# A change to a kernel

A Trainium2 kernel in raw Bass. Each change is traced through the code before it is run; then its result is given, and at the end why.

## The inputs

From the reference program:

~~~python
D_MODEL = 1024
BATCH = 1
SEQ = 2048
DEPTH = 1
CHUNK = 64
SB_BLOCK = 128
PLE_DIM = 256
MIX_WIDTH = D_MODEL
SB_WIDTH = MIX_WIDTH // 2
ML_WIDTH = MIX_WIDTH - SB_WIDTH
SB_HEADS = 8
SB_HEAD_DIM = SB_WIDTH // SB_HEADS
ML_HEADS = 4
ML_HEAD_DIM = ML_WIDTH // ML_HEADS
CONV_K = 4
EPS = 1e-6
SPLIT_SIZES = (SB_WIDTH, SB_WIDTH, SB_WIDTH, SB_WIDTH, ML_WIDTH, ML_WIDTH, ML_WIDTH, ML_WIDTH, ML_WIDTH, ML_HEADS, ML_HEADS)
N_IN = 4 * SB_WIDTH + 5 * ML_WIDTH + 2 * ML_HEADS
kernel_name = 'hybrid_stickbreaking_mlstm_block'
_drawn_inputs = setup_inputs
def setup_inputs(seed: int = 0) -> dict:
    key = jax.random.key(seed)
    ks = jax.random.split(key, 15)
    nrm = jax.random.normal
    f32 = jnp.float32
    return {
        'x': nrm(ks[0], (BATCH, SEQ, D_MODEL), f32),
        'p': nrm(ks[1], (DEPTH, BATCH, SEQ, PLE_DIM), f32),
        'pre_norm_w': 1.0 + 0.05 * nrm(ks[2], (DEPTH, D_MODEL), f32),
        'w_in': nrm(ks[3], (DEPTH, D_MODEL, N_IN), f32) * D_MODEL ** -0.5,
        'ml_conv_w': nrm(ks[4], (DEPTH, CONV_K, 2 * ML_WIDTH), f32) * CONV_K ** -0.5,
        'ml_conv_b': 0.02 * nrm(ks[5], (DEPTH, 2 * ML_WIDTH), f32),
        'ml_i_bias': 0.1 * nrm(ks[6], (DEPTH, ML_HEADS), f32),
        'ml_f_bias': jnp.linspace(3.0, 6.0, ML_HEADS, dtype=f32)[None, :] + 0.01 * nrm(ks[7], (DEPTH, ML_HEADS), f32),
        'sb_norm_w': 1.0 + 0.05 * nrm(ks[8], (DEPTH, SB_WIDTH), f32),
        'ml_norm_w': 1.0 + 0.05 * nrm(ks[9], (DEPTH, ML_WIDTH), f32),
        'w_out': nrm(ks[10], (DEPTH, MIX_WIDTH, D_MODEL), f32) * MIX_WIDTH ** -0.5,
        'post_norm_w': 1.0 + 0.05 * nrm(ks[11], (DEPTH, D_MODEL), f32),
        'ple_w_up': nrm(ks[12], (DEPTH, PLE_DIM, D_MODEL), f32) * PLE_DIM ** -0.5,
        'ple_w_gate': nrm(ks[13], (DEPTH, D_MODEL, D_MODEL), f32) * D_MODEL ** -0.5,
        'ple_b_gate': 0.02 * nrm(ks[14], (DEPTH, D_MODEL), f32),
    }
def setup_inputs(seed=0):
    import zlib
    import numpy as np
    out = dict(_drawn_inputs(seed))
    spreads = {}
    factors = {'ml_conv_b': 5.754, 'ml_i_bias': 64.0, 'ple_b_gate': 22.889}
    for name, (base, spread) in spreads.items():
        noise = np.random.default_rng([zlib.crc32(name.encode()), seed]).standard_normal(out[name].shape)
        drawn = base * np.exp(spread * noise) if base else spread * noise
        out[name] = __import__('jax').numpy.asarray(drawn.astype(out[name].dtype))
    for name, factor in factors.items():
        out[name] = (out[name] * factor).astype(out[name].dtype)
    return out
~~~

## The kernel

This version passes the check below. Parts that the changes do not touch are left out, as marked.

~~~python
from contextlib import ExitStack
import concourse.bass as bass
import concourse.mybir as mybir
P = 128
F32 = mybir.dt.float32
F32R = mybir.dt.float32r
BF16 = mybir.dt.bfloat16
ALU = mybir.AluOpType
ACT = mybir.ActivationFunctionType
AX = mybir.AxisListType
SEQ, D_MODEL, PLE = 2048, 1024, 256
SB_WIDTH, ML_WIDTH = 512, 512
SB_HEADS, SB_DIM = 8, 64
ML_HEADS, ML_DIM = 4, 128
CONV_K = 4
EPS = 1e-6
SB_SCALE = SB_DIM ** -0.5
ML_SCALE = ML_DIM ** -0.5
TOK = SEQ // P
KT = D_MODEL // P
GROUP = 512
TG = SEQ // GROUP
BANKS = 4
GATES = 2 * ML_HEADS
GATE_COL = 4 * SB_WIDTH + 5 * ML_WIDTH
EARLY = (2, 0, 1, 4, 5)
LATE = (6, 3, 8, 7)
GROUPS = len(EARLY)
MASKED = -1e30
BIG = 2.0 ** 100
LN_MAX = 40.0
def until(engine, semaphore, count):
# ... lines 33 to 39 stand in the diff
        sems = []
        def sem(name):
            sems.append(ctx.enter_context(nc.semaphore(name)))
            return sems[-1]
        ident = sb("a_ident", [P, P])
        cw = sb("conv_w", [P, 2 * TG, CONV_K])
        cb = sb("conv_b", [P, 2 * TG])
        pre_w = sb("pre_w", [P, D_MODEL])
        minus_half = sb("a_minus_half", [P, 1])
        eps = sb("a_eps", [P, 1])
        x_in = [sb(f"x_in{i}", [P, D_MODEL]) for i in range(2)]
        xn = [sb(f"xn{i}", [P, D_MODEL]) for i in range(2)]
        mean_sq = sb("a_mean_sq", [P, 2])
        mean_eps = sb("a_mean_eps", [P, 2])
        rstd = sb("a_rstd", [P, 2])
        uT_hi = sb("uT_hi", [P, KT, SEQ], F32R)
        uT_lo = sb("uT_lo", [P, KT, SEQ], F32R)
        wg_raw = sb("wg_raw", [P, KT, GATES])
        wg_pair = sb("wg_pair", [P, KT, 2 * GATES], F32R)
        wg_hi = sb("wg_hi", [P, KT, 2 * GATES], F32R)
# ... lines 60 to 65 left out
        pt = [ctx.enter_context(nc.psum_tensor(f"a_pt{i}", [P, GROUP], F32)) for i in range(2)]
        po = [ctx.enter_context(nc.psum_tensor(f"a_po{i}", [P, GROUP], F32)) for i in range(BANKS)]
# ... lines 68 to 88 left out
        evacuated = [sem(f"evacuated{i}") for i in range(BANKS)]
# ... lines 90 to 131 left out
        block = ctx.enter_context(nc.Block())
        @block.gpsimd
        def _(pool):
# ... lines 135 to 137 left out
            nc.gpsimd.memset(wg_hi[:, :, GATES:].bitcast(F32), 0.0).then_inc(wg_zeroed, 1)
# ... lines 139 to 141 left out
            for n in range(4):
                ks = slice(n * KT // 4, (n + 1) * KT // 4)
                pool.dma_start(w_raw[:, ks, :], w_view[:, ks, EARLY[0] * GROUP:(EARLY[0] + 1) * GROUP]).then_inc(first_w_loaded[n], 16)
            with nc.allow_non_contiguous_dma("eight gate columns"):
                pool.dma_start(wg_raw[:], w_view[:, :, GATE_COL:GATE_COL + GATES]).then_inc(wg_loaded, 16)
# ... lines 147 to 154 left out
            for g, columns in enumerate(EARLY[1:] + LATE[:1]):
                pool.wait_ge(w_lo_done, (g + 1) * KT)
                pool.dma_start(w_raw[:], w_view[:, :, columns * GROUP:(columns + 1) * GROUP]).then_inc(w_loaded, 16)
        @block.sync
        def _(sp):
# ... lines 160 to 163 left out
            def store_qk(n, t, rows, cols):
                i = t % 2
                sp.wait_ge(staged_hi[i], 2 * n + (t // 2 + 1))
                sp.dma_start(qk_hi[rows, cols], stage_hi[i][:, 0:GROUP].bitcast(F32)).then_inc(stored_hi[i], 16)
                sp.wait_ge(evacuated[t], n + 2)
                sp.dma_start(qk_lo[rows, cols], stage_lo[i][:].bitcast(F32)).then_inc(stored_lo[i], 16)
            def store_v(m, t):
# ... lines 171 to 173 left out
                sp.dma_start(v_pair[:, rows, 0, :].rearrange("h p d -> p h d"),
                             stage_hi[i][:, 0:GROUP].bitcast(F32).rearrange("p (h d) -> p h d", h=SB_HEADS))\
                    .then_inc(stored_hi[i], 16)
                sp.wait_ge(evacuated[t], n + 2)
                sp.dma_start(v_pair[:, rows, 1, :].rearrange("h p d -> p h d"),
# ... lines 179 to 185 left out
            sp.dma_start(pre_w[:], pre_norm_w.broadcast_to([P, D_MODEL])).then_inc(consts_loaded, 16)
# ... lines 187 to 190 left out
                for j in range(CONV_K):
                    sp.dma_start(cw[:, :, j], conv_w[j, :].rearrange("(c p) -> p c", p=P)).then_inc(conv_w_loaded, 16)
                sp.dma_start(cb[:], conv_b.rearrange("a (c p) -> p (a c)", p=P)).then_inc(conv_w_loaded, 16)
            def store_u(tile):
                for part, uT in enumerate((uT_hi, uT_lo)):
                    sp.dma_start(u_pair[tile, :, part, :, :], uT[:, :, tile * P:(tile + 1) * P].bitcast(F32))\
                        .then_inc(u_stored, 16)
            for m in range(2 * TG):
                for t in range(TG):
                    store_qk(m + TG, t, slice(m * P, (m + 1) * P), slice(t * GROUP, (t + 1) * GROUP))
                    if t % 2:
                        store_u(2 * m + t // 2)
            for m in range(2 * TG):
# ... lines 204 to 218 stand in the diff
                i = j % 2
                act.wait_ge(x_loaded[i], 32 * q + (16 * (j // 2) + 16))
                act.wait_ge(u_lo_done, 8 * q + (2 * j + 2))
                nc.scalar.activation(xn[i][:], x_in[i][:], ACT.Square, scale=D_MODEL ** -0.5,
                                     accum_out=mean_sq[:, i:i + 1]).then_inc(mean_sq_done, 1)
            def high(q, j):
                for h in range(2):
                    act.wait_ge(xpose_done, 8 * q + (2 * j + h + 1))
                    nc.scalar.copy(uT_hi[:, 4 * h:4 * h + 4, bass.ds((4 * q + j) * P, P)],
                                   pt[h][:].rearrange("p (k t) -> p k t", k=4)).then_inc(u_hi_done, 1)
            def split(g, ks=range(KT)):
                if g > 0:
                    act.wait_ge(w_loaded, 16 * g)
                for k in ks:
# ... lines 233 to 238 left out
                    nc.scalar.copy(w_hi[:, k, :], w_raw[:, k, :]).then_inc(w_hi_done, 1)
            def evacuate_hi(g, scale):
                def tile(m, t):
                    act.wait_ge(out_ready, 4 * m + (16 * g + t + 2))
                    act.wait_ge(stored_hi[t % 2], 32 * m + 16 * (2 * TG * g + t // 2 + 1))
                    act.wait_ge(evacuated[(t + 2) % BANKS], m + (TG * g + (1 if t < 2 else 2)))
                    nc.scalar.mul(stage_hi[t % 2][:, 0:GROUP], po[t][:], scale).then_inc(staged_hi[t % 2], 1)
                return tile
            def evacuate_conv(g):
# ... lines 248 to 251 left out
                def tile(m, t):
                    act.wait_ge(out_ready, 4 * m + (16 * g + t + 2))
                    act.wait_ge(halo_done, TG * m + (TG * TG * (g - 3) + t + 1))
                    nc.scalar.copy(conv_in[t % 2][:, HALO:], po[t][:]).then_inc(evacuated[t], 1)
# ... lines 256 to 274 left out
            for g, evacuate in ((1, evacuate_hi(1, -SB_SCALE)),
                                (2, evacuate_hi(2, 1.0)), (3, evacuate_conv(3)), (4, evacuate_conv(4))):
                if g == 2:
                    act.wait_ge(wg_loaded, 16)
                    nc.scalar.copy(wg_pair[:, :, 0:GATES], wg_raw[:]).then_inc(wg_hi_done, 1)
                    nc.scalar.copy(wg_hi[:, :, 0:GATES], wg_raw[:]).then_inc(wg_hi_done, 1)
                whole_group(act.Fori, evacuate, lambda ks: split(g + 1, ks))
            for t in (1, 3):
                act.wait_ge(out_ready, 16 * GROUPS + (t + 2))
                act.wait_ge(w_lo_done, (GROUPS + 1) * KT)
                nc.scalar.copy(w_raw[0:2 * GATES, t, :], po[t][0:2 * GATES, :]).then_inc(evacuated[t], 1)
        @block.vector
        def _(dve):
            for s, count in ([(x_read, 1), (x_read, 1), (u_lo_done, 4), (w_used, KT - 1), (out_ready, 1),
                              (tap_done, 2 * CONV_K)] +
                             [(s, 1) for s in evacuated + staged] +
# ... lines 291 to 305 left out
            def split(g, ks=range(KT)):
                for k in ks:
                    dve.wait_ge(w_hi_done, KT * g + (k + 1))
                    nc.vector.tensor_tensor(w_lo[:, k, :], w_raw[:, k, :], w_hi[:, k, :].bitcast(F32),
                                            ALU.subtract).then_inc(w_lo_done, 1)
            def evacuate_lo(g, factor):
                def tile(m, t):
                    dve.wait_ge(staged_hi[t % 2], 2 * m + (2 * TG * g + t // 2 + 1))
                    dve.wait_ge(stored_lo[t % 2], 32 * m + 16 * (2 * TG * g + t // 2 + 1))
                    nc.vector.scalar_tensor_tensor(out=stage_lo[t % 2][:], in0=po[t][:], scalar=factor,
                                                   in1=stage_hi[t % 2][:, 0:GROUP].bitcast(F32), op0=ALU.mult,
                                                   op1=ALU.subtract).then_inc(evacuated[t], 1)
                return tile
            def convolve(g):
                def tile(m, t):
# ... lines 321 to 327 left out
                    dve.wait_ge(evacuated[t], m + (TG * g + 2))
# ... lines 329 to 354 left out
            for g, evacuate in ((1, evacuate_lo(1, -SB_SCALE)),
                                (2, evacuate_lo(2, 1.0)), (3, convolve(3)), (4, convolve(4))):
                if g == 2:
                    dve.wait_ge(wg_hi_done, 1)
                    nc.vector.tensor_tensor(wg_pair[:, :, GATES:], wg_raw[:], wg_pair[:, :, 0:GATES].bitcast(F32),
# ... lines 360 to 366 left out
            for t in (0, 2):
                dve.wait_ge(out_ready, 16 * GROUPS + (t + 2))
                dve.wait_ge(w_lo_done, (GROUPS + 1) * KT)
                nc.vector.tensor_copy(w_raw[0:2 * GATES, t, :], po[t][0:2 * GATES, :]).then_inc(evacuated[t], 1)
        @block.tensor
        def _(pe):
            PARTS = ((1, 0), (0, 1), (0, 0))
# ... lines 374 to 382 left out
            def first_tile(q, j):
                pe.wait_ge(evacuated[j], q + 1)
                pe.wait_ge(u_lo_done, 8 * q + (2 * j + 2 + 4))
                final = 4 * q + j == TOK - 1
                for k in range(KT):
                    pe.wait_ge(w_lo_done, k + 1)
                    for n, (w_part, u_part) in enumerate(PARTS):
# ... lines 390 to 402 left out
            def group(g):
                for m in range(TG):
                    for t in range(BANKS):
                        pe.wait_ge(evacuated[t], TG * g + (m + 1))
                        first, final = (m, t) == (0, 0), (m, t) == (TG - 1, BANKS - 1)
                        for k in range(KT):
                            if first:
                                pe.wait_ge(w_lo_done, KT * g + (k + 1))
                            for n, (w_part, u_part) in enumerate(PARTS):
# ... lines 412 to 416 left out
                                mm.then_inc(w_used, 1)
                        mm.then_inc(out_ready, 1)
            with pe.Fori(1, GROUPS) as g:
                group(g)
            pe.wait_ge(wg_lo_done, 1)
            pe.wait_ge(wg_hi_done, 2)
            pe.wait_ge(wg_zeroed, 1)
            for t in range(TG):
                pe.wait_ge(evacuated[t], TG * GROUPS + 1)
                for k in range(KT):
                    for n, (w, u) in enumerate(((wg_hi, uT_lo), (wg_pair, uT_hi))):
                        mm = pe.matmul(po[t][0:2 * GATES, :], w[:, k, :], u[:, k, t * GROUP:(t + 1) * GROUP],
                                       start=(k == 0 and n == 0), stop=(k == KT - 1 and n == 1))
                mm.then_inc(out_ready, 1)
# ... lines 431 to 437 stand in the diff
        def sem(name):
            return ctx.enter_context(nc.semaphore(name))
        def psum(name, shape):
            return ctx.enter_context(nc.psum_tensor(name, shape, F32))
        BUFS, YS, PARTS, QS, US = 12, 4, 3, 3, 3
        units, jobs, groups, starts, ends, heads = [], [], [], [], [], []
        for head in range(SB_HEADS):
            heads.append(len(units))
            for group in range(TG):
                starts.append(len(units))
                for c in reversed(range(group + 1)):
                    for r in range(4):
                        keys = (r + 1) * P if c == group else GROUP
                        units.append((head, len(groups), r, c * GROUP, keys, c == group, c == 0))
                        r0 = r if c == group else 0
                        jobs.append((head, 4 * c + r, r0 * P, c == group and r == 0, c == 0 and r == 3))
                ends.append(len(units) - 1)
                groups.append((head, group))
        UNITS = len(units)
        heads.append(UNITS)
# ... lines 458 to 462 left out
        H_LAG, V_LAG, R_LAG, W_LAG, O_LAG, Y_LAG = 10, 12, 13, 14, 15, 16
# ... lines 464 to 491 left out
        kst = [kst_or_w, sb("kst1", [P, SEQ], F32R)]
        qst_hi = [sb(f"qst_hi{s}", [P, GROUP], F32R) for s in range(QS)]
        qst_lo = [sb(f"qst_lo{s}", [P, GROUP], F32R) for s in range(QS)]
        v = [v_or_qk, sb("b_v1", [P, TOK, 2 * SB_DIM], F32R)]
        buf = [sb(f"b_buf{s}", [P, GROUP]) for s in range(BUFS)]
        carry = sb("b_carry", [P, 8])
        aT = [sb(f"b_aT{s}", [P, GROUP]) for s in range(2)]
        a_hi = [sb(f"b_a_hi{s}", [P, GROUP], F32R) for s in range(PARTS)]
        a_lo = [sb(f"b_a_lo{s}", [P, GROUP], F32R) for s in range(PARTS)]
        o_sb = [sb(f"b_o_sb{s}", [P, GROUP]) for s in range(2)]
        y_out = [sb(f"b_y_out{s}", [P, 4, SB_DIM]) for s in range(2)]
        u_in = [t.rearrange("p (a k t) -> p a k t", a=2, k=KT) for t in spare]
        p_out = [sb(f"b_p_out{s}", [P, GROUP]) for s in range(2)]
        ident = sb("b_ident", [P, P])
        ident_b = sb("b_ident_b", [P, P], BF16)
        future = sb("b_future", [P, P], BF16)
        zeroed = sem("b_zeroed")
        consts_ready = sem("b_consts_ready")
# ... lines 510 to 516 stand in the diff
        ln_done = sem("ln_done")
        ends_masked = sem("ends_masked")
        future_hidden = sem("future_hidden")
        sp_done = sem("sp_done")
        seed_done = sem("seed_done")
        log_done = sem("log_done")
        carried = sem("carried")
        turned_done = sem("turned_done")
        aT_done = sem("aT_done")
        hi_done = sem("a_hi_done")
        lo_done = sem("a_lo_done")
        av_done = sem("av_done")
        o_copied = sem("o_copied")
        o_turned = sem("o_turned")
        o_read = sem("o_read")
        y_stored = [sem(f"y_stored{s}") for s in range(2)]
        u_loaded = [sem(f"b_u_loaded{s}") for s in range(US)]
# ... lines 534 to 543 left out
        raw = w_raw[:].rearrange("p k n -> p (k n)").rearrange("p (k n) -> p k n", n=D_MODEL)
        w_out_raw = [raw[:, k % 4, :] for k in range(KT)]
        def load_q(sp, n):
            head, group = groups[n]
            rows, cols, s = (slice(head * SB_DIM, (head + 1) * SB_DIM), slice(group * GROUP, (group + 1) * GROUP),
                             n % QS)
            for tile, part in ((qst_hi, qk_hi), (qst_lo, qk_lo)):
                sp.dma_start(tile[s][0:SB_DIM, :].bitcast(F32), part[rows, cols]).then_inc(q_loaded[s], 16)
                sp.dma_start(tile[s][SB_DIM:, :].bitcast(F32), part[rows, cols]).then_inc(q_loaded[s], 16)
        def load_k(sp, head, cols, loaded):
            rows = slice(SB_WIDTH + head * SB_DIM, SB_WIDTH + (head + 1) * SB_DIM)
            sp.dma_start(kst[head % 2][0:SB_DIM, cols].bitcast(F32), qk_hi[rows, cols]).then_inc(loaded, 16)
            sp.dma_start(kst[head % 2][SB_DIM:, cols].bitcast(F32), qk_lo[rows, cols]).then_inc(loaded, 16)
        def load_v(sp, head, tiles, loaded):
            rows = v_pair[head:head + 1, tiles.start * P:tiles.stop * P, :, :]
            sp.dma_start(v[head % 2][:, tiles, :].bitcast(F32), rows.rearrange("a (j p) b d -> p (a j) (b d)", p=P))\
                .then_inc(loaded, 16)
        def load_u(sp, f):
            sp.dma_start(u_in[f % US][:].bitcast(F32), u_pair[f % TOK]).then_inc(u_loaded[f % US], 16)
        H = ML_HEADS
        R = H * TOK
        g = GateRows(nc, ctx)
# ... lines 566 to 571 left out
        block = ctx.enter_context(nc.Block())
        @block.gpsimd
        def _(pool):
            for s in ended:
# ... lines 576 to 591 left out
            def split(m):
                cols = slice(jobs[m][2], GROUP)
# ... lines 594 to 599 left out
            def mlstm_constants():
# ... lines 601 to 609 left out
                for part in range(M_PARTS):
                    if part:
                        pool.wait_ge(g.sel_ready, part)
                    nc.gpsimd.affine_select(out=ml.sel[:], in_=ml.sel[:], compare_op=ALU.not_equal, fill=1.0,
                                            base=-part * H, pattern=[[-1, H], [0, P]], channel_multiplier=1)\
# ... lines 615 to 627 left out
        def _(sp):
            def store_y(n):
                head, group = groups[n]
                sp.wait_ge(o_read, n + 1)
                sp.dma_start(y_rows[group * GROUP:(group + 1) * GROUP, head * SB_DIM:(head + 1) * SB_DIM]
# ... lines 633 to 637 left out
            def load_late_w(n):
                until(sp, late_w_lo_done, KT * (n - 1))
                cols = slice(LATE[n] * GROUP, (LATE[n] + 1) * GROUP)
                sp.dma_start(w_raw[:], w_view[:, :, cols]).then_inc(late_w_loaded, 16)
            def load_mlstm(c):
                sp.wait_ge(late_stored[0], 16 * ((len(LATE) - 1) * TOK // 2 + 1))
                sp.wait_ge(late_stored[1], 16 * ((len(LATE) - 1) * TOK // 2 + 1))
                rows = slice(c * P, (c + 1) * P)
# ... lines 646 to 650 left out
            def step(n):
                if n in late_start:
                    f = late_start.index(n)
                    if f > 0 and f + US - 1 < TILES:
                        sp.wait_ge(late_done, f)
                        load_u(sp, f + US - 1)
# ... lines 657 to 661 left out
                if n - 1 in heads[1:] and heads.index(n - 1) + 1 < SB_HEADS:
                    sp.wait_ge(y_done, n - 1)
                    load_k(sp, heads.index(n - 1) + 1, slice(0, SEQ), k_loaded[(heads.index(n - 1) + 1) % 2])
                if n - V_LAG - 1 in heads[1:] and heads.index(n - V_LAG - 1) + 1 < SB_HEADS:
                    head = heads.index(n - V_LAG - 1) + 1
                    sp.wait_ge(av_done, n - V_LAG - 1)
                    load_v(sp, head, slice(0, TOK), v_loaded[head % 2])
# ... lines 669 to 680 left out
                if n == heads[SB_HEADS - 1] + V_LAG + 2:
                    sp.wait_ge(av_done, heads[SB_HEADS - 1])
                    for c in range(2):
                        sp.dma_start(ml.qk[c], ml_t[:, c * P:(c + 1) * P].rearrange("(j p) t -> p j t", p=P))\
                            .then_inc(ml.qk_loaded[c], 16)
                for k in range(4, KT):
                    if n == LATE_STEPS + (k - 4) // 2 + 1:
                        sp.wait_ge(w_out_lo_done, k - 3)
                        load_w_out(k)
            def load_gates():
                sp.wait_ge(gates_stored, 16 * TG)
                rows = gates_t.rearrange("(g h) (c t) -> g (h c) t", g=4, t=P)
                sp.dma_start(g.f_row[:], rows[1]).then_inc(g.f_loaded, 16)
                sp.dma_start(g.carry_row[:], rows[3]).then_inc(g.f_loaded, 16)
                sp.dma_start(g.floor_row[:], rows[2]).then_inc(g.i_loaded, 16)
                with nc.allow_non_contiguous_dma("eight biases"):
                    for h in range(H):
                        sp.dma_start(g.bias[h * TOK:(h + 1) * TOK, 1:2], ml_f_bias[0:1, h:h + 1].broadcast_to([TOK, 1]))\
                            .then_inc(g.f_loaded, 16)
                    sp.dma_start(g.i_row[:], rows[0]).then_inc(g.i_loaded, 16)
# ... lines 701 to 711 stand in the diff
                    load_q(sp, 2)
                    load_gates()
                if n == 12:
                    load_k(sp, 1, slice(0, SEQ), k_loaded[1])
                if n == 16:
                    load_v(sp, 1, slice(0, TOK), v_loaded[1])
                if n == GATE_PE[2]:
                    sp.wait_ge(g.parts, 5)
                    sp.dma_start(neg_m_rows.rearrange("a r t -> r a t"), ml.neg_m_parts[:]).then_inc(ml.neg_m_stored, 16)
                    other_loads(sp)
                step(n)
            for s in range(2):
                sp.wait_ge(y_stored[s], 16 * len(groups) // 2)
                sp.wait_ge(late_stored[s], 16 * TILES // 2)
        @block.tensor
        def _(pe):
# ... lines 728 to 732 left out
                    else:
                        pe.wait_ge(aT_done if kind == "job" else o_read, n + 1)
            def turn(m):
                tile = m // 4 * 4
                r0, key, slot = jobs[m][2] // P, m % 4 * P, slot_of_job[m]
                pe.wait_ge(log_done, tile + 4)
                free_turned(slot)
                for r in range(r0, 4):
                    mm = pe.transpose(turned[slot % 2][:, r * P:(r + 1) * P], buf[(tile + r) % BUFS][:, key:key + P],
                                      ident[:])
                mm.then_inc(turned_done, 1)
            def score(u):
                head, group, r, key0, keys, first, last = units[u]
# ... lines 746 to 754 stand in the diff
                q = slice(r * P, (r + 1) * P)
                out, k = y[u % YS][:, 0:keys], kst[head % 2][:, key0:key0 + keys]
                pe.matmul(out, qst_lo[group % QS][:, q], k, start=True, stop=False)
                pe.matmul(out, qst_hi[group % QS][:, q], k, start=False, stop=True).then_inc(y_done, 1)
            def hide_future(u):
                keys, first = units[u][4:6]
                if first:
                    pe.wait_ge(e_done, u + 1)
                    pe.matmul(y[u % YS][:, keys - P:keys], ident_b[:], future[:], start=False, stop=True,
                              skip_group_check=True).then_inc(future_hidden, 1)
            def times_v(m):
                head, block_of_keys, col, first, last = jobs[m]
                if m == 0:
                    pe.wait_ge(v_start_loaded, 16)
                if m == starts[1] or m in heads[1:]:
                    pe.wait_ge(v_loaded[head % 2], 16 * (head // 2) + 16)
                if first:
                    until(pe, o_copied, passed(ends, m))
                pe.wait_ge(lo_done, m + 1)
                pair = v[head % 2][:, block_of_keys, :]
                pe.matmul(o[:, col:], pair, a_lo[m % PARTS][:, col:], start=first, stop=False)
                pe.matmul(o[:, col:], pair, a_hi[m % PARTS][:, col:], start=False, stop=last).then_inc(av_done, 1)
            def turn_o(m):
                if m in ends:
                    k = ends.index(m)
                    slot = slot_of_out[k]
                    pe.wait_ge(o_copied, k + 1)
                    free_turned(slot)
                    for r in range(4):
                        mm = pe.transpose(turned[slot % 2][:, r * P:(r + 1) * P], o_sb[k % 2][:, r * P:(r + 1) * P],
                                          ident[:])
                    mm.then_inc(o_turned, 1)
# ... lines 787 to 794 stand in the diff
                    if n > 0 and t == 0 and part == 0:
                        pe.wait_ge(late_w_lo_done, KT * (n - 1) + k + 1)
                    u_part, w = ((0, w_lo), (1, w_hi), (0, w_hi))[part]
                    mm = pe.matmul(late[:], u_in[f % US][:, u_part, k, :], w[:, k, :], start=(i == 0),
                                   stop=(i == PASSES - 1))
                    if t == TOK - 1 and part == 2 and k < KT - 1:
                        mm.then_inc(late_w_used, 1)
                    if i == PASSES - 1:
                        mm.then_inc(late_done, 1)
            def gates_turned(i):
                slot = slot_of_gate[i]
                bank = turned[slot % 2]
                free_turned(slot)
                if i == 0:
# ... lines 809 to 816 left out
                else:
                    pe.wait_ge(g.act, 6)
                    for n, t in enumerate((g.a_row, g.carry_row, g.floor_row, g.key_row)):
# ... lines 820 to 841 left out
        def _(act):
# ... lines 843 to 847 left out
            def weights(m):
                cols = slice(jobs[m][2], GROUP)
# ... lines 850 to 853 left out
            def log_one_plus_exp(u):
                keys, first = units[u][4:6]
                cols = slice(0, keys - 1 if first else keys)
# ... lines 857 to 872 left out
            def split_w(n):
                for late_n in range(1, len(LATE)):
                    for k in range(KT):
                        if n == split_step(late_n, k) + 1:
# ... lines 877 to 881 left out
                            nc.scalar.copy(w_hi[:, k, :], w_raw[:, k, :]).then_inc(late_w_hi_done, 1)
# ... lines 883 to 888 left out
            def gates_exp(n):
                if n == 21:
                    act.wait_ge(g.dve, 1)
                    nc.scalar.activation(g.sp_row[:], g.f_row[:], ACT.Exp).then_inc(g.act, 1)
                if n == 22:
                    act.wait_ge(g.act, 1)
                    nc.scalar.activation(g.sp_row[:], g.sp_row[:], ACT.Ln, bias=1.0).then_inc(g.act, 1)
                if n == 37:
                    act.wait_ge(g.dve, 11)
                    nc.scalar.activation(g.chunk_decay[:], g.chunk_decay[:], ACT.Exp).then_inc(g.act, 1)
                if n == 40:
                    act.wait_ge(g.dve, 12)
                    nc.scalar.activation(g.key_row[:], g.a_row[:], ACT.Exp, bias=g.m_col[:, 1:2]).then_inc(g.act, 1)
                if n == 41:
                    act.wait_ge(g.dve, 14)
                    nc.scalar.activation(g.carry_row[:], g.m_row[:], ACT.Exp, bias=g.m_col[:, 0:1], scale=-1.0)\
                        .then_inc(g.act, 1)
# ... lines 906 to 913 stand in the diff
                    carry_over(n - C_LAG)
                if has(n - R_LAG):
                    copy_o(n - R_LAG)
                if has(n - X_LAG):
                    weights(n - X_LAG)
                if has(n - E_LAG):
                    log_one_plus_exp(n - E_LAG)
                if n + 1 in late_start[1:]:
                    read_late(late_start.index(n + 1) - 1)
                split_w(n)
                gates_exp(n)
                for k in range(KT):
                    if n == LATE_STEPS + k // 2:
                        split_w_out(k)
        @block.vector
        def _(dve):
# ... lines 930 to 940 left out
            def softplus(u):
                keys, first = units[u][4:6]
                cols = slice(0, keys - 1 if first else keys)
# ... lines 944 to 964 left out
            def gates(n):
# ... lines 966 to 1022 left out
                if n in (41, 42, 43):
                    part = n - 41
                    if part:
                        dve.wait_ge(g.parts, 2 * part)
                    else:
                        dve.wait_ge(g.dve, 13)
                    nc.vector.tensor_copy(ml.neg_m_parts[:, part, :], ml.neg_m_row[:]).then_inc(g.parts, 1)
                    if part < M_PARTS - 1:
                        dve.wait_ge(g.parts, 2 * part + 1)
                        nc.vector.tensor_tensor(ml.neg_m_row[:], ml.neg_m_row[:], ml.neg_m_parts[:, part, :],
# ... lines 1033 to 1042 left out
            def split_w(n):
                for late_n in range(1, len(LATE)):
                    for k in range(KT):
                        if n == split_step(late_n, k) + 2:
                            dve.wait_ge(late_w_hi_done, KT * (late_n - 1) + k + 1)
                            nc.vector.tensor_tensor(w_lo[:, k, :], w_raw[:, k, :], w_hi[:, k, :].bitcast(F32),
# ... lines 1049 to 1068 left out
def split_weights(nc, tiles, raw, hi, lo, loaded, hi_done, lo_done):
    N = len(raw)
    every = range(len(tiles))
    def load(sp, ks=every):
        for k in ks:
            until(sp, lo_done, k - N + 1)
            sp.dma_start(raw[k % N][:, 0:D_MODEL], tiles[k]).then_inc(loaded[k % N], 16)
    def high(act, ks=every):
        for k in ks:
            act.wait_ge(loaded[k % N], 16 * (k // N + 1))
            nc.scalar.copy(hi[k], raw[k % N][:, 0:D_MODEL]).then_inc(hi_done, 1)
    def low(dve, ks=every):
        for k in ks:
            dve.wait_ge(hi_done, k + 1)
            nc.vector.tensor_tensor(lo[k], raw[k % N][:, 0:D_MODEL], hi[k].bitcast(F32), ALU.subtract)\
# ... lines 1084 to 1087 left out
M_PARTS = 3
class MlstmBuffers:
    def __init__(self, nc, ctx, qk_slots):
        def sb(name, shape, dt=F32):
            return ctx.enter_context(nc.sbuf_tensor(name, shape, dt))
# ... lines 1093 to 1101 left out
        self.neg_m = sb("c_neg_m", [M_PARTS * H, SEQ], BF16)
        self.neg_m_stored = ctx.enter_context(nc.semaphore("neg_m_stored"))
        self.neg_m_loaded = ctx.enter_context(nc.semaphore("neg_m_loaded"))
# ... lines 1105 to 1111 left out
        self.norm_w_loaded = ctx.enter_context(nc.semaphore("c_norm_w_loaded"))
        self.qk_loaded, self.v_loaded, self.gates_loaded = (
            [ctx.enter_context(nc.semaphore(f"{name}{s}")) for s in range(2)]
            for name in ("c_qk_loaded", "c_v_loaded", "c_gates_loaded"))
class GateRows:
    def __init__(self, nc, ctx):
        def row(name, shape):
            return ctx.enter_context(nc.sbuf_tensor(name, shape, F32))
        def sem(name):
            return ctx.enter_context(nc.semaphore(name))
# ... lines 1122 to 1150 left out
def mlstm_and_output_projection(nc, ml, x, w_hi, w_lo, post_norm_w, ml_t, proj_n, y_rows,
                                residual, ring, ring_loaded, ring_tiles, h_stored):
    with ExitStack() as ctx:
        def sb(name, shape, dt=F32):
            return ctx.enter_context(nc.sbuf_tensor(name, shape, dt))
        def sem(name):
            return ctx.enter_context(nc.semaphore(name))
        def psum(name, shape):
            return ctx.enter_context(nc.psum_tensor(name, shape, F32))
# ... lines 1160 to 1164 left out
        post_w = sb("c_post_w", [P, D_MODEL])
# ... lines 1166 to 1173 left out
        y_in = [sb(f"c_y_in{s}", [P, SB_WIDTH]) for s in range(2)]
        x_in = [sb(f"c_x{s}", [P, D_MODEL]) for s in range(2)]
        h_out = [sb(f"c_h{s}", [P, D_MODEL]) for s in range(2)]
# ... lines 1177 to 1181 left out
        y = [sb(f"c_y{s}", [P, D_MODEL]) for s in range(2)]
        squares = sb("c_squares", [P, D_MODEL])
# ... lines 1184 to 1225 left out
        block = ctx.enter_context(nc.Block())
# ... lines 1227 to 1238 left out
        def tile(c):
            return bass.ds(c * P, P) if not isinstance(c, int) else slice(c * P, (c + 1) * P)
        def at(c):
            return bass.ds(c, 1) if not isinstance(c, int) else slice(c, c + 1)
# ... lines 1243 to 1245 left out
        def _(sp):
            def step(c, s):
                if has(c, 0) and not (isinstance(c, int) and c < 2):
                    until(sp, update_done, 2 * c - 2)
                    src = ml_t[:, tile(c)].rearrange("(j p) t -> p j t", p=P)
# ... lines 1251 to 1259 left out
                if isinstance(c, int) and c == 1:
                    sp.dma_start(post_w[:], post_norm_w.broadcast_to([P, D_MODEL])).then_inc(post_w_loaded, 16)
# ... lines 1262 to 1273 left out
            def prefetch(slots):
                for n in slots:
                    sp.dma_start(ring[n][:, 0:D_MODEL], ring_tiles[n]).then_inc(ring_loaded[n], 16)
# ... lines 1277 to 1282 left out
        def _(pe):
# ... lines 1284 to 1331 left out
            def project(d, s, n):
                until(pe, yT_lo_done, 2 * d + 2)
                until(pe, out_read, 2 * d - 1 + n)
                for k in range(KT):
                    for j, (yT, w) in enumerate(((yT_lo, w_hi), (yT_hi, w_lo), (yT_hi, w_hi))):
# ... lines 1337 to 1358 left out
        def _(act):
# ... lines 1360 to 1392 left out
            def square(b, s):
                act.wait_ge(y_loaded[s], loads(b, s, 16))
                until(act, ss_done, 2 * b)
                nc.scalar.activation(squares[:, 0:SB_WIDTH], y_in[s][:],
                                     ACT.Square, scale=SB_DIM ** -0.5).then_inc(squares_done, 1)
                until(act, ml_y_done, b + 1)
                nc.scalar.activation(squares[:, SB_WIDTH:], num[:, :, 0:ML_DIM], ACT.Square, scale=ML_DIM ** -0.5)\
                    .then_inc(squares_done, 1)
            def evacuate(d, s, n):
                until(act, out_done, 2 * d + n + 1)
                until(act, post_mean_done, 2 * d)
                nc.scalar.activation(junk[:, n, :], out[n][:], ACT.Square, scale=D_MODEL ** -0.5,
# ... lines 1405 to 1429 left out
        def _(pool):
            def head_norms(b, s):
# ... lines 1432 to 1438 left out
                nc.gpsimd.tensor_tensor(y[s][:, 0:SB_WIDTH], y[s][:, 0:SB_WIDTH], gates[s][:, 0:GROUP], ALU.mult)\
# ... lines 1440 to 1463 left out
        def _(dve):
# ... lines 1465 to 1474 left out
            def mean_squares(b):
                for n, (first, heads, width) in enumerate(((0, SB_HEADS, SB_DIM), (SB_WIDTH, H, ML_DIM))):
# ... lines 1477 to 1479 left out
                    nc.vector.tensor_reduce(ss[:, (0, SB_HEADS)[n]:(SB_HEADS, SB_HEADS + H)[n]],
                                            squares[:, first:first + heads * width]
                                            .rearrange("p (h d) -> p h d", h=heads), AX.X, ALU.add)\
                        .then_inc(ss_done, 1)
            def norm_heads(b, s):
                until(dve, rstd_done, b + 1)
                until(dve, y_turned, 2 * b - 2)
                nc.vector.tensor_tensor(y[s][:, 0:SB_WIDTH].rearrange("p (h d) -> p h d", h=SB_HEADS),
                                        y_in[s][:].rearrange("p (h d) -> p h d", h=SB_HEADS),
                                        rstd[:, 0:SB_HEADS].unsqueeze(2).broadcast_to([P, SB_HEADS, SB_DIM]),
                                        ALU.mult).then_inc(scaled_done, 1)
                until(dve, silu_done, b + 1)
                for h in range(H):
                    i = nc.vector.scalar_tensor_tensor(
                        out=y[s][:, SB_WIDTH + h * ML_DIM:SB_WIDTH + (h + 1) * ML_DIM], in0=num[:, h, 0:ML_DIM],
# ... lines 1495 to 1560 left out
def layer_embedding(nc, p, ple_b_gate, residual, result, gate_hi, gate_lo, up_lo, ring, ring_loaded, tiles, h_stored):
    with ExitStack() as ctx:
        def sb(name, shape, dt=F32):
            return ctx.enter_context(nc.sbuf_tensor(name, shape, dt))
        def sem(name):
            return ctx.enter_context(nc.semaphore(name))
        def psum(name, shape):
            return ctx.enter_context(nc.psum_tensor(name, shape, F32))
        PT = PLE // P
        LOADS = 4
        w_up_hi = sb("d_w_up_hi", [P, PT, D_MODEL], F32R)
        w_hi = [gate_hi[:, k, :] for k in range(KT)] + [w_up_hi[:, k, :] for k in range(PT)]
        w_lo = [gate_lo[:, k, :] for k in range(KT)] + [up_lo[:, k, :] for k in range(PT)]
        bias = sb("d_bias", [P, D_MODEL])
        ident = sb("d_ident", [P, P])
        h_in = [sb(f"d_h{q}", [P, D_MODEL]) for q in range(LOADS)]
# ... lines 1577 to 1579 left out
        gate = [sb(f"d_gate{s}", [P, D_MODEL]) for s in range(2)]
# ... lines 1581 to 1609 left out
        block = ctx.enter_context(nc.Block())
# ... lines 1611 to 1617 left out
        def _(sp):
# ... lines 1619 to 1627 left out
            sp.dma_start(bias[:], ple_b_gate.broadcast_to([P, D_MODEL])).then_inc(bias_loaded, 16)
# ... lines 1629 to 1642 left out
        def _(pe):
            def turn(n, j):
# ... lines 1645 to 1647 left out
                for i, (k0, count) in enumerate(PIECES):
# ... lines 1649 to 1654 left out
            def multiply(n, j, first):
                t, s = LOADS * n + j, j % 2
                until(pe, lo_done, 3 * t + 3)
                for b in range(4):
# ... lines 1659 to 1662 left out
                    half = slice(b % 2 * GROUP, (b % 2 + 1) * GROUP)
                    ks = range(KT) if b < 2 else range(KT, KT + PT)
                    for k in ks:
                        if first:
                            pe.wait_ge(w_lo_done, k + 1)
                        for i, (a, w) in enumerate(((hT_lo, w_hi), (hT_hi, w_lo), (hT_hi, w_hi))):
# ... lines 1669 to 1677 left out
        def _(act):
            act.preload_act_table_set("sigmoid_and_others")
            def high(n, j):
                t, s = LOADS * n + j, j % 2
                for i, (k0, count) in enumerate(PIECES):
# ... lines 1683 to 1685 left out
            def step(n, j):
# ... lines 1687 to 1689 left out
                for b in range(2):
                    half = slice(b * GROUP, (b + 1) * GROUP)
# ... lines 1692 to 1697 left out
        def _(dve):
            def low(n, j):
                t, s = LOADS * n + j, j % 2
                for i, (k0, count) in enumerate(PIECES):
# ... lines 1702 to 1706 left out
            def step(n, j):
                t, s = LOADS * n + j, j % 2
                until(dve, stored[s], 16 * (LOADS // 2 * n + j // 2))
                for b in range(2):
                    half = slice(b * GROUP, (b + 1) * GROUP)
# ... lines 1712 to 1716 left out
                for b in range(2):
                    half = slice(b * GROUP, (b + 1) * GROUP)
# ... lines 1719 to 1728 left out
def hybrid_block(nc, x, p, pre_norm_w, w_in, ml_conv_w, ml_conv_b, ml_i_bias, ml_f_bias, sb_norm_w, ml_norm_w,
# ... lines 1730 to 1732 left out
    qk_hi = scratch("qk_hi", [2 * SB_WIDTH, SEQ])
    qk_lo = scratch("qk_lo", [2 * SB_WIDTH, SEQ])
    ml_t = scratch("ml_t", [2 * ML_WIDTH, SEQ])
    proj_n = scratch("proj_n", [SEQ, len(LATE) * GROUP])
    v_pair = scratch("v_pair", [SB_HEADS, SEQ, 2, SB_DIM])
    u_pair = scratch("u_pair", [TOK, P, 2, KT, P])
    y_rows = scratch("y_rows", [SEQ, SB_WIDTH])
    gates_t = scratch("gates_t", [2 * GATES, SEQ])
    neg_m_rows = scratch("neg_m_rows", [M_PARTS, ML_HEADS * TOK, P], BF16)
    residual = scratch("residual", [SEQ, D_MODEL])
    with ExitStack() as ctx:
        def sb(name, shape, dt=F32):
            return ctx.enter_context(nc.sbuf_tensor(name, shape, dt))
        w_raw = sb("w_raw", [P, KT, GROUP])
        w_split = sb("w_split", [P, 2, KT, GROUP], F32R)
# ... lines 1748 to 1759 stand in the diff
        ple_tiles = [w[k * P:(k + 1) * P, :] for w in (ple_w_gate[0], ple_w_up[0]) for k in range(w.shape[0] // P)]
        h_stored = [ctx.enter_context(nc.semaphore(f"h_stored{n}")) for n in range(2)]
        w_out_tiles = [w_out[0][k * P:(k + 1) * P, :] for k in range(KT)]
        ml = MlstmBuffers(nc, ctx, qk_slots)
        raw = w_raw[:].rearrange("p k n -> p (k n)")
        ring = [raw[:, n * D_MODEL:(n + 1) * D_MODEL] for n in range(4)] + ml.gates
        def other_loads(sp):
            sp.wait_ge(ml.neg_m_stored, 16)
            sp.dma_start(ml.neg_m[:], neg_m_rows.rearrange("a (h c) t -> (a h) (c t)", h=ML_HEADS))\
                .then_inc(ml.neg_m_loaded, 16)
            with nc.allow_non_contiguous_dma("two norms' weights, a row tile in a column"):
                for n, w in enumerate((sb_norm_w, ml_norm_w)):
                    sp.dma_start(ml.norm_w[:, n * KT // 2:(n + 1) * KT // 2], w.rearrange("a (k p) -> p (a k)", p=P))\
                        .then_inc(ml.norm_w_loaded, 16)
# ... lines 1774 to 1780 stand in the diff
        layer_embedding(nc, p[0, 0], ple_b_gate, residual, out[0], w_out_hi, w_out_lo, up_lo, ring, ring_loaded,
                        ple_tiles, h_stored)
_INS = ['x', 'p', 'pre_norm_w', 'w_in', 'ml_conv_w', 'ml_conv_b', 'ml_i_bias', 'ml_f_bias', 'sb_norm_w', 'ml_norm_w',
        'w_out', 'post_norm_w', 'ple_w_up', 'ple_w_gate', 'ple_b_gate']
def kernel(**inputs):
    import numpy as np
    import concourse.bacc as bacc
    from concourse.bass_utils import run_bass_kernel_spmd
    nc = bacc.Bacc("TRN2", target_bir_lowering=False, num_devices=1)
    arrays, args = {}, []
    for name in _INS:
        a = np.ascontiguousarray(inputs[name])
        arrays[f"in_{name}"] = a
        args.append(nc.dram_tensor(f"in_{name}", a.shape, mybir.dt.from_np(a.dtype), kind="ExternalInput").ap())
    out = nc.dram_tensor("out", (1, SEQ, D_MODEL), F32, kind="ExternalOutput").ap()
    hybrid_block(nc, *args, out)
    return run_bass_kernel_spmd(nc, [arrays], core_ids=[0]).results[0]["out"]
~~~

## The check

Each version is built for the chip and then run in the instruction-level simulator with its race detector on. The run must end, and the outputs must be finite and agree with the reference within bounds. A version can fail by a data race, a semaphore race, a deadlock, NaN or inf, wrong values, a read of memory that it has not written, or a refusal by the build. The simulator fills memory that was never written with NaN and refuses most reads of bytes that still belong to an earlier tile.

## Change 1, to the kernel above

~~~diff
--- before.py
+++ after.py
@@ -33,7 +33,7 @@
     if not isinstance(count, int) or count > 0:
         engine.wait_ge(semaphore, count)
 def input_projection(nc, x, pre_norm_w, w_in, conv_w, conv_b, w_raw, w_hi, w_lo, qk_hi, qk_lo, v_pair, ml_t, u_pair,
-                     gates_t, gates_stored):
+                     gates_t, gates_stored, load_first):
     with ExitStack() as ctx:
         def sb(name, shape, dt=F32):
             return ctx.enter_context(nc.sbuf_tensor(name, shape, dt))
@@ -204,15 +204,16 @@
                 for t in range(TG):
                     sp.wait_ge(staged[t], m + 2)
                     sp.dma_start(ml_t[m * P:(m + 1) * P, t * GROUP:(t + 1) * GROUP], stage[t]).then_inc(stored[t], 16)
-            for t in range(TG):
-                sp.wait_ge(evacuated[t], GROUPS * TG + 2)
-                sp.dma_start(gates_t[:, t * GROUP:(t + 1) * GROUP], w_raw[0:2 * GATES, t, :]).then_inc(gates_stored, 16)
             for t in range(BANKS):
                 sp.wait_ge(stored[t], 16 * ((GROUPS - 3) * TG + 1))
             for i in range(2):
                 sp.wait_ge(stored_hi[i], 16 * (6 * TG + 1))
                 sp.wait_ge(stored_lo[i], 16 * (6 * TG + 1))
             sp.wait_ge(u_stored, 16 * 2 * TOK)
+            load_first(sp)
+            for t in range(TG):
+                sp.wait_ge(evacuated[t], GROUPS * TG + 2)
+                sp.dma_start(gates_t[:, t * GROUP:(t + 1) * GROUP], w_raw[0:2 * GATES, t, :]).then_inc(gates_stored, 16)
         @block.scalar
         def _(act):
             def square(q, j):
@@ -431,7 +432,7 @@
         return sems
 def attention_and_projection(nc, qk_hi, qk_lo, v_pair, u_pair, w_view, w_raw, w_hi, w_lo, spare, kst_or_w, v_or_qk, ml,
                              w_out_tiles, w_out_hi, w_out_lo, ml_t, y_rows, proj_n, ml_i_bias, ml_f_bias,
-                             gates_t, gates_stored, neg_m_rows, other_loads, ended):
+                             gates_t, gates_stored, first_k_loaded, first_u_loaded, neg_m_rows, other_loads, ended):
     with ExitStack() as ctx:
         def sb(name, shape, dt=F32):
             return ctx.enter_context(nc.sbuf_tensor(name, shape, dt))
@@ -510,7 +511,6 @@
         q_loaded = [sem(f"q_loaded{s}") for s in range(QS)]
         k_loaded = [sem(f"k_loaded{s}") for s in range(2)]
         v_loaded = [sem(f"b_v_loaded{s}") for s in range(2)]
-        k_start_loaded = sem("b_k_start_loaded")
         v_start_loaded = sem("b_v_start_loaded")
         y_done = sem("y_done")
         e_done = sem("e_done")
@@ -701,11 +701,11 @@
                     for h in range(H):
                         sp.dma_start(g.bias[h * TOK:(h + 1) * TOK, 0:1], ml_i_bias[0:1, h:h + 1].broadcast_to([TOK, 1]))\
                             .then_inc(g.i_loaded, 16)
-            load_k(sp, 0, slice(0, GROUP), k_start_loaded)
             load_q(sp, 0)
+            load_u(sp, 1)
             load_v(sp, 0, slice(0, 4), v_start_loaded)
             load_q(sp, 1)
-            load_k(sp, 0, slice(GROUP, SEQ), k_loaded[0])
+            load_u(sp, 2)
             load_v(sp, 0, slice(4, TOK), v_loaded[0])
             for n in range(STEPS):
                 if n == 4:
@@ -746,9 +746,9 @@
                 if u in starts:
                     pe.wait_ge(q_loaded[group % QS], 64 * (group // QS) + 64)
                 if u == 0:
-                    pe.wait_ge(k_start_loaded, 32)
-                if u == starts[1] or u in heads[1:]:
-                    pe.wait_ge(k_loaded[head % 2], 32 * (head // 2) + 32)
+                    pe.wait_ge(first_k_loaded, 32)
+                if u in heads[1:]:
+                    pe.wait_ge(k_loaded[head % 2], 32 * ((head + 1) // 2))
                 until(pe, log_done, u - YS + 1)
                 if u >= YS:
                     until(pe, carried, passed(carrying, u - YS + 1))
@@ -787,8 +787,10 @@
             def project(n):
                 f, passes = passes_of(n)
                 n, t = f // TOK, f % TOK
-                if passes[0] == 0:
-                    pe.wait_ge(u_loaded[f % US], 16 * (f // US) + 16)
+                if f == 0:
+                    pe.wait_ge(first_u_loaded, 16)
+                if passes[0] == 0 and f > 0:
+                    pe.wait_ge(u_loaded[f % US], 16 * ((f + US - 1) // US) + (16 if f % US else 0))
                     until(pe, late_read, f)
                 for i in passes:
                     k, part = i // 3, i % 3
@@ -906,8 +908,6 @@
                 if n == 42:
                     act.wait_ge(g.dve, 15)
                     nc.scalar.activation(g.floor_row[:], g.floor_row[:], ACT.Exp).then_inc(g.act, 1)
-            for f in range(US):
-                load_u(act, f)
             act.preload_act_table_set("natural_log_exp_and_others")
             for n in range(STEPS):
                 if has(n - C_LAG):
@@ -1748,12 +1748,21 @@
         w_hi, w_lo = w_split[:, 0, :, :], w_split[:, 1, :, :]
         w_out_hi = w_split[:].rearrange("p a k n -> p (a k n)").rearrange("p (k n) -> p k n", k=KT)
         gates_stored = ctx.enter_context(nc.semaphore("gates_stored"))
+        first_k_loaded = ctx.enter_context(nc.semaphore("first_k_loaded"))
+        first_u_loaded = ctx.enter_context(nc.semaphore("first_u_loaded"))
+        with nc.sbuf_tensor("spare", [P, KT * D_MODEL], F32R) as spare:
+            pass
+        def load_first(sp):
+            for part, source in enumerate((qk_hi, qk_lo)):
+                sp.dma_start(spare[part * SB_DIM:(part + 1) * SB_DIM, 0:2 * D_MODEL].bitcast(F32),
+                             source[SB_WIDTH:SB_WIDTH + SB_DIM, :]).then_inc(first_k_loaded, 16)
+            sp.dma_start(spare[:, 2 * D_MODEL:4 * D_MODEL].bitcast(F32), u_pair[0]).then_inc(first_u_loaded, 16)
         ended = input_projection(nc, x[0], pre_norm_w, w_in[0], ml_conv_w[0], ml_conv_b, w_raw, w_hi, w_lo,
-                         qk_hi, qk_lo, v_pair, ml_t, u_pair, gates_t, gates_stored)
-        spare = sb("spare", [P, KT * D_MODEL], F32R)
+                         qk_hi, qk_lo, v_pair, ml_t, u_pair, gates_t, gates_stored, load_first)
+        sb("spare_held", [P, KT * D_MODEL], F32R)
         w_out_lo = spare[:].rearrange("p (k n) -> p k n", k=KT)
-        u_slots = [spare[:, k * D_MODEL:(k + 2) * D_MODEL] for k in (0, 2, 6)]
-        kst_or_w = spare[:, 4 * D_MODEL:6 * D_MODEL]
+        u_slots = [spare[:, k * D_MODEL:(k + 2) * D_MODEL] for k in (2, 4, 6)]
+        kst_or_w = spare[:, 0:2 * D_MODEL]
         v_or_qk = sb("v_or_qk", [P, TOK, 2 * SB_DIM], F32R)
         qk_slots = [v_or_qk[:, n * KT:(n + 1) * KT, :].rearrange("p j t -> p (j t)").bitcast(F32) for n in range(2)]
         ring_loaded = [ctx.enter_context(nc.semaphore(f"ring_loaded{n}")) for n in range(6)]
@@ -1774,7 +1783,7 @@
         w_view = w_in[0].rearrange("(k p) n -> p k n", p=P)
         attention_and_projection(nc, qk_hi, qk_lo, v_pair, u_pair, w_view, w_raw, w_hi, w_lo, u_slots, kst_or_w,
                                  v_or_qk, ml, w_out_tiles, w_out_hi, w_out_lo, ml_t, y_rows, proj_n, ml_i_bias, ml_f_bias,
-                                 gates_t, gates_stored, neg_m_rows, other_loads, ended)
+                                 gates_t, gates_stored, first_k_loaded, first_u_loaded, neg_m_rows, other_loads, ended)
         mlstm_and_output_projection(nc, ml, x[0], w_out_hi, w_out_lo, post_norm_w, ml_t, proj_n, y_rows, residual,
                                     ring, ring_loaded, ple_tiles, h_stored)
         up_lo = v_or_qk[:].rearrange("p j t -> p (j t)").rearrange("p (k n) -> p k n", n=D_MODEL)
~~~

### Trace

1. The hunks, in order.
   - `input_projection` takes `load_first`.
   - The SP tail of the projection moves the four `gates_t` stores behind the `stored`, `stored_hi`, `stored_lo` and `u_stored` waits, with `load_first(sp)` between.
   - `attention_and_projection` takes `first_k_loaded` and `first_u_loaded`.
   - `k_start_loaded` goes.
   - The SP prologue drops both `load_k(sp, 0, ...)` calls and gains `load_u(sp, 1)` and `load_u(sp, 2)`.
   - `score` has new K waits.
   - `project` has new waits on `first_u_loaded` and `u_loaded`.
   - ACT loses its three `load_u` calls.
   - The outer function adds two semaphores, creates `spare` in a `with` that ends at once, defines `load_first`, allocates `spare_held`, and moves the slots: K to columns 0:2048, u to k = 2, 4, 6.
   - The attention call passes the new names.

2. Tail order on SP. Could the moved gate stores block something? Each store waits `evacuated[t]` at GROUPS * TG + 2 = 22. The 22nd increment comes from ACT or DVE copying `po[t]` into `w_raw`. Those copies wait on `out_ready` and `w_lo_done`, neither of which SP raises at its tail. The stores still feed `gates_stored`, which `load_gates` awaits at 16 * TG. No cycle arises here.

3. Data read by `load_first`. K rows `source[SB_WIDTH:SB_WIDTH + SB_DIM, :]` were written through `stored_hi` and `stored_lo`. Three groups of 16 stores over two slots make 24 per slot, and 6 * TG = 24, plus the initial one in the constant. `u_pair[0]` is covered by `u_stored` at 16 * 2 * 16, two stores for each of 16 tiles. The Trainium skill's DMA page says only a completion semaphore at its full count shows that data has landed; these are full counts, so the sources are ready.

4. Destination of `load_first`. `spare` is 8 * 1024 * 4 = 32768 bytes per partition, released at once, so the projection's first tensors can lie on it. The new loads touch only the first 16384 bytes. In declaration order those hold `a_ident` 512, `conv_w` 128, `conv_b` 32, `pre_w` 4096, two small columns, `x_in` 8192 and part of `xn`; `uT_hi` begins beyond about 21 KB. Is any of them live then? The final `ml_t` stores follow the convolutions that use `conv_w` and `conv_b`, and the norm and transposes precede every tile projected for those convolutions. The remaining gate matmuls read `wg_*` and `uT_*`, beyond the range. The uses visible are ordered by the `stored` waits; aliases in the omitted lines 60 to 65 cannot be judged.

5. Second allocation. `spare_held` has the same shape and is taken after the projection's stack has been released, which keeps the address under stack order. The DMA for u pairs a `[128, 2048]` destination with `u_pair[0]` of `[128, 2, 8, 128]`: equal counts of 2048 per partition, differing ranks. No printed line shows whether the builder objects, so no verdict rests on it.

6. K waits. Unit 0 waits `first_k_loaded` at 32, from two DMAs of 16. For later heads the threshold is `32 * ((head + 1) // 2)`. Head 1: 32 on slot 1, its first load. Head 2: 32 on slot 0, whose first `load_k` is now head 2's. Head 3: 64; head 4: 64; head 6: 96; head 7: 128 on slot 1, its fourth load. All agree. Unit `starts[1]` needs no wait since the first load carries all 2048 columns.

7. Reuse of K's columns. `w_out_lo[0]` and `[1]` now cover `kst[0]`, formerly `[4]` and `[5]`. Their split comes at `LATE_STEPS`, two steps earlier than before. `kst[0]` is last read at unit 279, as heads have 40 units each. The value of `LATE_STEPS` is left out, so this margin stays unsettled.

8. u waits. Increments first: `load_u` adds 16 to `u_loaded[f % US]`, US = 3. Tile 0 now uses `first_u_loaded`, so slot 0 receives its first increment at f = 3. Slots 1 and 2 receive 16 each in the prologue for f = 1 and f = 2. The passing wait was `16 * (f // US) + 16`, giving 16 for f = 0, 1 and 2, so no starting credit exists.

9. The new wait is `16 * ((f + US - 1) // US) + (16 if f % US else 0)`. For f = 3: 5 // 3 = 1, remainder 0, so 16 on slot 0, which matches. For f = 6: 8 // 3 = 2, so 32, the second load; correct. For f = 1: 3 // 3 = 1, and f % 3 = 1 adds 16, so the threshold is 32 on slot 1. Only 16 has been given for tile 1.

10. Can slot 1 reach 32 before tile 1 runs? Its next load is tile 4. SP's step has `f > 0 and f + US - 1 < TILES`, then `sp.wait_ge(late_done, f)`, then `load_u(sp, f + US - 1)`. Tile 4 is loaded at f = 2, behind `late_done` 2. PE adds the second `late_done` only at the last pass of tile 1, and PE stands before that tile's first pass. SP at f = 1 loads tile 3 into slot 0, which does not help. PE waits for SP's tile 4 load, and SP waits for PE's tile 1 result.

11. Does another line feed `u_loaded[1]`? The ACT loop over `range(US)` is removed, and the prologue calls cover tiles 1 and 2 once each. The same excess stands in the middle: f = 31 asks 16 * 11 + 16 = 192, while slot 1 has had 11 loads, 176, for tiles up to 31. At f = 62 the wait asks 16 * 21 + 16 = 352 against 21 loads, 336, with no later tile in that slot to come.

12. Weighing. The `spare` overlay and the reuse of K's columns are at most possible faults, resting partly on unprinted lines. The tile 1 wait is certain on every schedule: a threshold of 32 with only 16 deliverable before it. The forecast is that PE and SP halt on each other early in the attention block.

Verdict before the run: it deadlocks (chance of passing: 4 in 100).

### Result

The version deadlocked.

~~~text
DeadlockException: Deadlock detected!
simulate(): machine quiescent with 26 timeline(s) still parked — deadlock:
  core 0 I-11919: parked on SemWait { wait: SyncWait { sync_type: semaphore, id: 178, ant_name: Some("y_done"), wait_mode: sem_ge_imm, wait_value: Some(6), wait_reg: None }, receive_overhead_ns: 8 }
  core 0 I-15254: parked on SemWait { wait: SyncWait { sync_type: semaphore, id: 182, ant_name: Some("future_hidden"), wait_mode: sem_ge_imm, wait_value: Some(5), wait_reg: None }, receive_overhead_ns: 7 }
[cut]
~~~

## Trying a fix

Steps 9 and 10 found it: tile 1's wait asks `u_loaded[1]` for 32 against 16. PE's own line is likely in the cut part; the waits on `y_done` 6 and `future_hidden` 5 lack PE increments for units 5 and 4. The rounded-up quotient alone counts the loads.

~~~diff
--- before.py
+++ after.py
@@ -791,5 +791,5 @@
                     pe.wait_ge(first_u_loaded, 16)
                 if passes[0] == 0 and f > 0:
-                    pe.wait_ge(u_loaded[f % US], 16 * ((f + US - 1) // US) + (16 if f % US else 0))
+                    pe.wait_ge(u_loaded[f % US], 16 * ((f + US - 1) // US))
                     until(pe, late_read, f)
                 for i in passes:
~~~

The thresholds become 16 for tiles 1, 2 and 3, 32 for tiles 4, 5 and 6, and 336 for tile 62, each the number of loads through that tile. No wait can then pass before its own load. The remaining risk lies in what the deadlock hid: `w_out_lo[0:2]` over `kst[0]`, where left-out waits likely order the reuse. That risk is modest. Chance of passing: 88 in 100.

The patched version passed the check.

The run confirms that the threshold was the one fault this check met; the patched version was not run on a chip. The patch cures it: each tile still waits for its own load, and no order is added. Nothing of the change is given up: the first K and u loads stay in the projection's tail. The K waits need no such mend. The thresholds that the forecast lists are 16 times the number of loads into the tile's own slot, not that number itself. What the forecast says of the waits ordering the reuse of `kst[0]` is a guess at left-out lines.

## Why change 1 failed

The rule is that a wait may ask a semaphore for no more than can be added without the waiting engine going past that wait. The code's own counts show the breach. Before the change every slot, slot 0 included, had its first load from ACT, so `16 * (f // US) + 16` matched the loads. A chip would hang too (not run): the Trainium skill's page on debugging hangs lists an unsatisfiable semaphore wait as a cause.

The trace in hindsight. The verdict was right, and steps 9 and 10 decided it. The excess that step 11 recounts for f = 31 and f = 62 holds as well.

Step 4 left aliases in omitted lines open, step 5 the differing ranks in the u DMA, and step 7 the margin that depends on `LATE_STEPS`. The patched version differs only in the threshold and keeps all three, so the build accepts the DMA and the simulator's race detector raised nothing on the others.

To carry over. When increments move from one semaphore to another, recount every threshold on the first from the increments that can still arrive while the waiting engine stands at that wait. In a ring of buffers, do this for every slot, and see whether the refill itself waits on work behind that wait.
